# Vector-engine evacuation of the MLP up-projection chunks, rescheduled within the shared MLP body

A Trainium2 kernel in raw Bass, reviewed for correctness before it was run.

## The reference

~~~python
import math
import jax, jax.numpy as jnp
from jax import lax
import numpy as np
D_MODEL = 2048
BATCH = 1
SEQ = 256
DEPTH = 1
GRID_W = 64
CTX_LEN = 256
N_MIXERS = 3
N_MOD = 6
MLP_HIDDEN = 4 * D_MODEL
NORM_EPS = 1e-6
FNET_GROUPS = 8
FNET_GROUP_DIM = D_MODEL // FNET_GROUPS
HGRN_EXPAND = 128
HGRN_HEADS = D_MODEL // HGRN_EXPAND
HGRN_DK = HGRN_EXPAND
HGRN_DV = D_MODEL // HGRN_HEADS
HGRN_F = HGRN_HEADS * HGRN_DK
HGRN_CHUNK = 16
DIFF_HEAD_DIM = 128
DIFF_HEADS = D_MODEL // (2 * DIFF_HEAD_DIM)
DIFF_V_DIM = 2 * DIFF_HEAD_DIM
Q_BLOCK = 128
ROPE_BASE = 10000.0
F32 = jnp.float32
def rms_norm(x, g):
    xf = x.astype(F32)
    y = xf * lax.rsqrt(jnp.mean(xf * xf, axis=-1, keepdims=True) + NORM_EPS)
    return (y * g.astype(F32)).astype(x.dtype)
def modulate(h, shift, scale):
    return h * (1 + scale) + shift
def sqrelu_mlp(h, w1, w2):
    return jnp.square(jax.nn.relu(h @ w1)) @ w2
def axial_rope_tables(n_tokens, dim):
    rows = n_tokens // GRID_W
    row = jnp.broadcast_to(jnp.arange(rows)[:, None], (rows, GRID_W)).reshape(-1).astype(F32)
    col = jnp.broadcast_to(jnp.arange(GRID_W)[None, :], (rows, GRID_W)).reshape(-1).astype(F32)
    n_freq = dim // 4
    inv = ROPE_BASE ** (-jnp.arange(n_freq, dtype=F32) / n_freq)
    ang = jnp.concatenate([row[:, None] * inv, col[:, None] * inv], axis=-1)
    return jnp.cos(ang), jnp.sin(ang)
def apply_rope(x, cos, sin):
    xf = x.astype(F32)
    x1, x2 = jnp.split(xf, 2, axis=-1)
    return jnp.concatenate([x1 * cos - x2 * sin, x1 * sin + x2 * cos], axis=-1).astype(x.dtype)
def fourier_mix(h):
    B, L, D = h.shape
    hg = h.astype(F32).reshape(B, L, FNET_GROUPS, FNET_GROUP_DIM)
    return jnp.fft.fftn(hg, axes=(1, 3)).real.reshape(B, L, D).astype(h.dtype)
def hgrn_lower_bounds(p):
    cs = jnp.cumsum(jax.nn.softmax(p.astype(F32), axis=0), axis=0)
    return cs - cs[0:1]
def chunk_gla(q, k, v, logf, s0):
    B, H, L, dk = q.shape
    C = HGRN_CHUNK
    N = L // C
    r = lambda t: jnp.moveaxis(t.astype(F32).reshape(B, H, N, C, t.shape[-1]), 2, 0)
    bcum = jnp.cumsum(logf.astype(F32).reshape(B, H, N, C, dk), axis=3)
    xs = (r(q), r(k), r(v), jnp.moveaxis(bcum, 2, 0))
    mask = jnp.tril(jnp.ones((C, C), dtype=bool))[:, :, None]
    def step(s, inp):
        qc, kc, vc, bc = inp
        bl = bc[:, :, -1:, :]
        decay = jnp.exp(jnp.where(mask, bc[:, :, :, None, :] - bc[:, :, None, :, :], -jnp.inf))
        a = jnp.einsum('bhtd,bhsd,bhtsd->bhts', qc, kc, decay)
        o = jnp.einsum('bhts,bhsv->bhtv', a, vc) + jnp.einsum('bhtd,bhdv->bhtv', qc * jnp.exp(bc), s)
        s = jnp.exp(bl[:, :, 0, :])[..., None] * s + jnp.einsum('bhsd,bhsv->bhdv', kc * jnp.exp(bl - bc), vc)
        return s, o
    s_final, o = lax.scan(step, s0.astype(F32), xs)
    return jnp.moveaxis(o, 0, 2).reshape(B, H, L, v.shape[-1]), s_final
def hgrn2_mixer(h_lat, h_ctx, w_in, lb, gnorm, w_out, ctx_out):
    lb = lb.reshape(2, HGRN_HEADS, HGRN_DK)
    def project(h):
        B, L, _ = h.shape
        q, zf, zb, v, g = jnp.split(h @ w_in, [HGRN_F, 2 * HGRN_F, 3 * HGRN_F, 3 * HGRN_F + D_MODEL], axis=-1)
        hd = lambda t: t.reshape(B, L, HGRN_HEADS, -1).transpose(0, 2, 1, 3)
        return hd(q), hd(zf), hd(zb), hd(v), hd(g)
    def forget(z, lbd):
        zf = z.astype(F32)
        l = lbd[None, :, None, :]
        logf = jnp.logaddexp(jnp.log(l), jnp.log1p(-l) + jax.nn.log_sigmoid(zf))
        key = (1 - l) * jax.nn.sigmoid(-zf)
        return logf, key
    def readout(o, g, dtype):
        B, H, L, _ = o.shape
        y = rms_norm(o, gnorm) * jax.nn.silu(g.astype(F32))
        return y.transpose(0, 2, 1, 3).reshape(B, L, H * HGRN_DV).astype(dtype) @ w_out
    flip = lambda t: jnp.flip(t, axis=2)
    qc, zfc, zbc, vc, gc = project(h_ctx)
    ql, zfl, zbl, vl, gl = project(h_lat)
    s0 = jnp.zeros((qc.shape[0], HGRN_HEADS, HGRN_DK, HGRN_DV), F32)
    lfc, kfc = forget(zfc, lb[0])
    o_cf, s_f = chunk_gla(qc, kfc, vc, lfc, s0)
    lfl, kfl = forget(zfl, lb[0])
    o_lf, _ = chunk_gla(ql, kfl, vl, lfl, s_f)
    lbc, kbc = forget(zbc, lb[1])
    o_cb, s_b = chunk_gla(flip(qc), flip(kbc), flip(vc), flip(lbc), s0)
    lbl, kbl = forget(zbl, lb[1])
    o_lb, _ = chunk_gla(flip(ql), flip(kbl), flip(vl), flip(lbl), s_b)
    y_lat = readout(o_lf + flip(o_lb), gl, h_lat.dtype)
    y_ctx = readout(o_cf + flip(o_cb), gc, h_ctx.dtype) if ctx_out else None
    return y_lat, y_ctx
def diff_core(q, k, v, lam):
    s = jnp.einsum('bhmqd,bhmkd->bhmqk', q, k).astype(F32) * (DIFF_HEAD_DIM ** -0.5)
    p = jax.nn.softmax(s, axis=-1)
    a = p[:, :, 0] - lam * p[:, :, 1]
    return jnp.einsum('bhqk,bhkv->bhqv', a.astype(v.dtype), v)
def diff_attention(h_lat, h_ctx, w_qkv, lam_p, subln, w_out, lambda_init, cos, sin, ctx_out):
    def project(h):
        B, L, _ = h.shape
        q, k, v = jnp.split(h @ w_qkv, 3, axis=-1)
        q = q.reshape(B, L, DIFF_HEADS, 2, DIFF_HEAD_DIM).transpose(0, 2, 3, 1, 4)
        k = k.reshape(B, L, DIFF_HEADS, 2, DIFF_HEAD_DIM).transpose(0, 2, 3, 1, 4)
        v = v.reshape(B, L, DIFF_HEADS, DIFF_V_DIM).transpose(0, 2, 1, 3)
        return q, k, v
    def merge(o, dtype):
        B, H, L, _ = o.shape
        o = rms_norm(o, subln) * (1 - lambda_init)
        return o.transpose(0, 2, 1, 3).reshape(B, L, H * DIFF_V_DIM).astype(dtype) @ w_out
    lp = lam_p.astype(F32)
    lam = jnp.exp(jnp.sum(lp[0] * lp[1])) - jnp.exp(jnp.sum(lp[2] * lp[3])) + lambda_init
    q_c, k_c, v_c = project(h_ctx)
    q_l, k_l, v_l = project(h_lat)
    q_l, k_l = apply_rope(q_l, cos, sin), apply_rope(k_l, cos, sin)
    k_all = jnp.concatenate([k_c, k_l], axis=3)
    v_all = jnp.concatenate([v_c, v_l], axis=2)
    B, H, _, L, d = q_l.shape
    nb = L // Q_BLOCK
    q_blocks = jnp.moveaxis(q_l.reshape(B, H, 2, nb, Q_BLOCK, d), 3, 0)
    o_blocks = lax.map(lambda qb: diff_core(qb, k_all, v_all, lam), q_blocks)
    o_l = jnp.moveaxis(o_blocks, 0, 2).reshape(B, H, L, DIFF_V_DIM)
    y_lat = merge(o_l, h_lat.dtype)
    y_ctx = merge(diff_core(q_c, k_c, v_c, lam), h_ctx.dtype) if ctx_out else None
    return y_lat, y_ctx
def first_inputs(seed: int = 0) -> dict:
    key = jax.random.key(seed)
    ks = jax.random.split(key, 20)
    n_slot = lambda m: len(range(m, DEPTH, N_MIXERS))
    n_a, n_b, n_c = n_slot(0), n_slot(1), n_slot(2)
    D = D_MODEL
    nrm = lambda k, shape, s: jax.random.normal(k, shape, F32) * s
    return {
        'x': nrm(ks[0], (BATCH, SEQ, D), 1.0),
        'c': nrm(ks[1], (BATCH, D), 1.0),
        'ctx': nrm(ks[2], (BATCH, CTX_LEN, D), 1.0),
        'c_ctx': nrm(ks[3], (D,), 1.0),
        'w_mod': nrm(ks[4], (DEPTH, D, N_MOD * D), D ** -0.5),
        'b_mod': nrm(ks[5], (DEPTH, N_MOD * D), 0.01),
        'norm_g': 1.0 + nrm(ks[6], (DEPTH, 4, D), 0.02),
        'w_mlp_in': nrm(ks[7], (DEPTH, D, MLP_HIDDEN), D ** -0.5),
        'w_mlp_out': nrm(ks[8], (DEPTH, MLP_HIDDEN, D), MLP_HIDDEN ** -0.5),
        'fnet_w_out': nrm(ks[9], (n_a, D, D), D ** -0.5),
        'hgrn_w_in': nrm(ks[10], (n_b, D, 3 * HGRN_F + 2 * D), D ** -0.5),
        'hgrn_lb': nrm(ks[11], (DEPTH, 2, HGRN_F), 0.1),
        'hgrn_gnorm': 1.0 + nrm(ks[12], (n_b, HGRN_DV), 0.02),
        'hgrn_w_out': nrm(ks[13], (n_b, D, D), D ** -0.5),
        'diff_w_qkv': nrm(ks[14], (n_c, D, 3 * D), D ** -0.5),
        'diff_lambda': nrm(ks[15], (n_c, 4, DIFF_HEAD_DIM), 0.1),
        'diff_subln': 1.0 + nrm(ks[16], (n_c, DIFF_V_DIM), 0.02),
        'diff_w_out': nrm(ks[17], (n_c, D, D), D ** -0.5),
    }
def first_block(x, c, ctx, c_ctx, w_mod, b_mod, norm_g, w_mlp_in, w_mlp_out, fnet_w_out, hgrn_w_in, hgrn_lb, hgrn_gnorm, hgrn_w_out, diff_w_qkv, diff_lambda, diff_subln, diff_w_out):
    L = x.shape[1]
    cos, sin = axial_rope_tables(L, DIFF_HEAD_DIM)
    lower_bounds = hgrn_lower_bounds(hgrn_lb)
    silu_c = jax.nn.silu(c)
    silu_cc = jax.nn.silu(c_ctx)
    for i in range(DEPTH):
        mixer, slot = i % N_MIXERS, i // N_MIXERS
        ctx_out = i < DEPTH - 1
        ctx_in = ctx_out or mixer != 0
        sh1, sc1, g1, sh2, sc2, g2 = jnp.split((silu_c @ w_mod[i] + b_mod[i])[:, None, :], N_MOD, axis=-1)
        h_lat = modulate(rms_norm(x, norm_g[i, 0]), sh1, sc1)
        h_ctx = None
        if ctx_in:
            csh1, csc1, cg1, csh2, csc2, cg2 = jnp.split(silu_cc @ w_mod[i] + b_mod[i], N_MOD, axis=-1)
            h_ctx = modulate(rms_norm(ctx, norm_g[i, 0]), csh1, csc1)
        if mixer == 0:
            y_lat = fourier_mix(h_lat) @ fnet_w_out[slot]
            y_ctx = fourier_mix(h_ctx) @ fnet_w_out[slot] if ctx_out else None
        elif mixer == 1:
            y_lat, y_ctx = hgrn2_mixer(h_lat, h_ctx, hgrn_w_in[slot], lower_bounds[i], hgrn_gnorm[slot], hgrn_w_out[slot], ctx_out)
        else:
            lambda_init = 0.8 - 0.6 * math.exp(-0.3 * i)
            y_lat, y_ctx = diff_attention(h_lat, h_ctx, diff_w_qkv[slot], diff_lambda[slot], diff_subln[slot], diff_w_out[slot], lambda_init, cos, sin, ctx_out)
        x = x + g1 * rms_norm(y_lat, norm_g[i, 1])
        x = x + g2 * rms_norm(sqrelu_mlp(modulate(rms_norm(x, norm_g[i, 2]), sh2, sc2), w_mlp_in[i], w_mlp_out[i]), norm_g[i, 3])
        if ctx_out:
            ctx = ctx + cg1 * rms_norm(y_ctx, norm_g[i, 1])
            ctx = ctx + cg2 * rms_norm(sqrelu_mlp(modulate(rms_norm(ctx, norm_g[i, 2]), csh2, csc2), w_mlp_in[i], w_mlp_out[i]), norm_g[i, 3])
    return x
CHUNK = 64
HEAD_DIM = 128
N_HEADS_SB = 8
N_HEADS_FOX = 8
W_SB = N_HEADS_SB * HEAD_DIM
W_FOX = N_HEADS_FOX * HEAD_DIM
MIX_WIDTH = W_SB + W_FOX
IN_COLS = 3 * W_SB + 3 * W_FOX + N_HEADS_FOX
D_FF = 4 * D_MODEL
EPS = 1e-6
def rmsnorm(x, g):
    xf = x.astype(jnp.float32)
    var = jnp.mean(xf * xf, axis=-1, keepdims=True)
    return (xf * lax.rsqrt(var + EPS) * g.astype(jnp.float32)).astype(x.dtype)
def head_rmsnorm(o, g):
    of = o.astype(jnp.float32)
    of = of * lax.rsqrt(jnp.mean(of * of, axis=-1, keepdims=True) + EPS)
    b, h, s, d = o.shape
    of = jnp.transpose(of, (0, 2, 1, 3)).reshape(b, s, h * d)
    return (of * g.astype(jnp.float32)).astype(o.dtype)
def split_heads(t, n_heads):
    b, s, _ = t.shape
    return jnp.transpose(t.reshape(b, s, n_heads, HEAD_DIM), (0, 2, 1, 3))
def stick_breaking_attention(q, k, v):
    seq = q.shape[2]
    scale = HEAD_DIM ** -0.5
    outs = []
    for i in range(seq // Q_BLOCK):
        end = (i + 1) * Q_BLOCK
        qb = q[:, :, i * Q_BLOCK:end]
        kb = k[:, :, :end]
        vb = v[:, :, :end]
        z = jnp.einsum('bhqd,bhkd->bhqk', qb, kb).astype(jnp.float32) * scale
        t_pos = i * Q_BLOCK + jnp.arange(Q_BLOCK)
        s_pos = jnp.arange(end)
        causal = s_pos[None, :] < t_pos[:, None]
        log_beta = jax.nn.log_sigmoid(z)
        log_keep = jnp.where(causal, jax.nn.log_sigmoid(-z), 0.0)
        rest = lax.cumsum(log_keep, axis=3, reverse=True) - log_keep
        a = jnp.where(causal, jnp.exp(log_beta + rest), 0.0)
        outs.append(jnp.einsum('bhqk,bhkd->bhqd', a.astype(v.dtype), vb))
    return jnp.concatenate(outs, axis=2)
def forgetting_attention(q, k, v, log_f):
    seq = q.shape[2]
    scale = HEAD_DIM ** -0.5
    c = lax.cumsum(log_f.astype(jnp.float32), axis=2)
    outs = []
    for i in range(seq // Q_BLOCK):
        end = (i + 1) * Q_BLOCK
        qb = q[:, :, i * Q_BLOCK:end]
        kb = k[:, :, :end]
        vb = v[:, :, :end]
        z = jnp.einsum('bhqd,bhkd->bhqk', qb, kb).astype(jnp.float32) * scale
        z = z + c[:, :, i * Q_BLOCK:end, None] - c[:, :, None, :end]
        t_pos = i * Q_BLOCK + jnp.arange(Q_BLOCK)
        s_pos = jnp.arange(end)
        causal = s_pos[None, :] <= t_pos[:, None]
        p = jax.nn.softmax(jnp.where(causal, z, -jnp.inf), axis=-1)
        outs.append(jnp.einsum('bhqk,bhkd->bhqd', p.astype(v.dtype), vb))
    return jnp.concatenate(outs, axis=2)
def second_inputs(seed: int = 0) -> dict:
    key = jax.random.key(seed)
    ks = jax.random.split(key, 12)
    f32 = jnp.float32
    x = jax.random.normal(ks[0], (BATCH, SEQ, D_MODEL), f32)
    g_attn = 1.0 + 0.05 * jax.random.normal(ks[1], (DEPTH, D_MODEL), f32)
    w_in = jax.random.normal(ks[2], (DEPTH, D_MODEL, IN_COLS), f32) * D_MODEL ** -0.5
    b_f = jax.random.uniform(ks[3], (DEPTH, N_HEADS_FOX), f32, 1.0, 4.0)
    g_out_sb = 1.0 + 0.05 * jax.random.normal(ks[4], (DEPTH, W_SB), f32)
    g_out_fox = 1.0 + 0.05 * jax.random.normal(ks[5], (DEPTH, W_FOX), f32)
    w_out = jax.random.normal(ks[6], (DEPTH, MIX_WIDTH, D_MODEL), f32) * MIX_WIDTH ** -0.5
    g_mlp = 1.0 + 0.05 * jax.random.normal(ks[7], (DEPTH, D_MODEL), f32)
    w_up = jax.random.normal(ks[8], (DEPTH, D_MODEL, D_FF), f32) * D_MODEL ** -0.5
    w_down = jax.random.normal(ks[9], (DEPTH, D_FF, D_MODEL), f32) * D_FF ** -0.5
    g_final = 1.0 + 0.05 * jax.random.normal(ks[10], (D_MODEL,), f32)
    return {"x": x, "g_attn": g_attn, "w_in": w_in, "b_f": b_f,
            "g_out_sb": g_out_sb, "g_out_fox": g_out_fox, "w_out": w_out,
            "g_mlp": g_mlp, "w_up": w_up, "w_down": w_down, "g_final": g_final}
def second_block(x, g_attn, w_in, b_f, g_out_sb, g_out_fox, w_out, g_mlp, w_up, w_down, g_final):
    o0 = 3 * W_SB
    o1 = o0 + 3 * W_FOX
    for l in range(DEPTH):
        h = rmsnorm(x, g_attn[l])
        proj = jnp.einsum('bsd,de->bse', h, w_in[l])
        qa = split_heads(proj[..., 0:W_SB], N_HEADS_SB)
        ka = split_heads(proj[..., W_SB:2 * W_SB], N_HEADS_SB)
        va = split_heads(proj[..., 2 * W_SB:o0], N_HEADS_SB)
        qf = split_heads(proj[..., o0:o0 + W_FOX], N_HEADS_FOX)
        kf = split_heads(proj[..., o0 + W_FOX:o0 + 2 * W_FOX], N_HEADS_FOX)
        vf = split_heads(proj[..., o0 + 2 * W_FOX:o1], N_HEADS_FOX)
        f_logit = proj[..., o1:].astype(jnp.float32) + b_f[l].astype(jnp.float32)
        log_f = jnp.transpose(jax.nn.log_sigmoid(f_logit), (0, 2, 1))
        o_sb = stick_breaking_attention(qa, ka, va)
        o_fox = forgetting_attention(qf, kf, vf, log_f)
        mixed = jnp.concatenate([head_rmsnorm(o_sb, g_out_sb[l]),
                                 head_rmsnorm(o_fox, g_out_fox[l])], axis=-1)
        x = x + jnp.einsum('bse,ed->bsd', mixed, w_out[l])
        h2 = rmsnorm(x, g_mlp[l])
        u = jax.nn.relu(jnp.einsum('bsd,df->bsf', h2, w_up[l]))
        x = x + jnp.einsum('bsf,fd->bsd', u * u, w_down[l])
    return rmsnorm(x, g_final)
def setup_inputs(seed=0):
    out = dict(first_inputs(seed))
    for name, value in second_inputs(seed + 1).items():
        if name != "x":
            out[name + "_2"] = value
    return out
def reference(
    x, c, ctx, c_ctx, w_mod, b_mod, norm_g, w_mlp_in, w_mlp_out, fnet_w_out, hgrn_w_in, hgrn_lb,
    hgrn_gnorm, hgrn_w_out, diff_w_qkv, diff_lambda, diff_subln, diff_w_out, g_attn_2, w_in_2,
    b_f_2, g_out_sb_2, g_out_fox_2, w_out_2, g_mlp_2, w_up_2, w_down_2, g_final_2,
):
    x = first_block(
        x, c, ctx, c_ctx, w_mod, b_mod, norm_g, w_mlp_in, w_mlp_out, fnet_w_out, hgrn_w_in,
        hgrn_lb, hgrn_gnorm, hgrn_w_out, diff_w_qkv, diff_lambda, diff_subln, diff_w_out,
    )
    return second_block(
        x, g_attn_2, w_in_2, b_f_2, g_out_sb_2, g_out_fox_2, w_out_2, g_mlp_2, w_up_2, w_down_2,
        g_final_2,
    )
_drawn_inputs = setup_inputs
def setup_inputs(seed=0):
    import zlib
    import numpy as np
    out = dict(_drawn_inputs(seed))
    spreads = {}
    factors = {'b_mod': 3.573}
    for name, (base, spread) in spreads.items():
        noise = np.random.default_rng([zlib.crc32(name.encode()), seed]).standard_normal(out[name].shape)
        drawn = base * np.exp(spread * noise) if base else spread * noise
        out[name] = __import__('jax').numpy.asarray(drawn.astype(out[name].dtype))
    for name, factor in factors.items():
        out[name] = (out[name] * factor).astype(out[name].dtype)
    return out
~~~

## The kernel before

This version deadlocked:

~~~text
DeadlockException: Deadlock detected!
simulate(): machine quiescent with 39 timeline(s) still parked — deadlock:
  core 0 I-10535: parked on SemWait { wait: SyncWait { sync_type: semaphore, id: 105, ant_name: Some("high_ready"), wait_mode: sem_ge_reg, wait_value: None, wait_reg: Some("DVE_tmp_10532") }, receive_overhead_ns: 7 }
  core 0 I-12464: parked on SemWait { wait: SyncWait { sync_type: semaphore, id: 104, ant_name: Some("raw_used"), wait_mode: sem_ge_reg, wait_value: None, wait_reg: Some("SP_tmp_429") }, receive_overhead_ns: 0 }
  core 0 I-12558: parked on DeviceAcquire { device: Engine { engine: DVE, component: WAIT_STAGE }, role: OTHER, parts: DeviceParts { mask: 65535, mode: 0 } }
  core 0 I-1346: parked on SemWait { wait: SyncWait { sync_type: semaphore, id: 127, ant_name: Some("mod_read"), wait_mode: sem_ge_imm, wait_value: Some(6), wait_reg: None }, receive_overhead_ns: 8 }
  core 0 I-2267: parked on DeviceAcquire { device: Engine { engine: PE, component: WAIT_STAGE }, role: OTHER, parts: DeviceParts { mask: 65535, mode: 0 } }
  core 0 I-2267: parked on SemWait { wait: SyncWait { sync_type: semaphore, id: 106, ant_name: Some("low_first"), wait_mode: sem_ge_reg, wait_value: None, wait_reg: Some("PE_tmp_2264") }, receive_overhead_ns: 29 }
  core 0 I-2268: parked on DeviceAcquire { device: Engine { engine: PE, component: WAIT_STAGE }, role: OTHER, parts: DeviceParts { mask: 65535, mode: 0 } }
[cut]
~~~

Parts that the change does not touch are left out, as marked.

~~~python
from collections import defaultdict
from contextlib import ExitStack, contextmanager
import numpy as np
import concourse.bass as bass
from concourse import mybir
P = 128
SEQ = 256
D = 2048
TT = SEQ // P
KT = D // P
CW = 512
NC = D // CW
HALVES = KT // 2
LEAD = 4
RAW = 4
QUARTERS = 4
HD = 128
HEADS = 8
GH = 4
GROUPS = 4
EPS = 1e-6
GROUP_DIM = 256
FG = D // GROUP_DIM
MASKED = -1e30
C_ID, C_GE, C_LE, C_ONE, C_SB, C_FOX = 0, 128, 256, 384, 512, 896
C_ALL = 1280
V_C, V_G0, V_G2, V_GA, V_GM, V_GO = (KT * i for i in range(6))
V_ALL = 6 * KT
GATE_AHEAD = 15
FNET_AFTER = range(2, 14)
SEQ_AHEAD = 5
GATE_ROWS = 10
SHIFT_AT = GATE_AHEAD + len(FNET_AFTER) - KT
MOD_AFTER = (2, 5, 8, 11, 14, 18, 22, 26)
MOD_LOOPS = KT // len(MOD_AFTER)
TURN_BANKS = (4, 5, 6, 7, 0, 1, 2, 3)
SLOTS = {5: (("z", 0),), 7: (("z", 1), ("mid", 0)), 10: (("z", 2), ("mid", 1), ("out", 0)),
         13: (("z", 3), ("mid", 2), ("out", 1)), 15: (("mid", 3), ("out", 2)), 18: (("out", 3),),
         21: (("turn", 0),), 23: (("turn", 1),)}
LAST_SLOTS = {0: (("z", 0),), 1: (("z", 1),), 2: (("mid", 0),), 3: (("z", 2), ("mid", 1), ("out", 0)),
              5: (("z", 3), ("mid", 2), ("out", 1)), 7: (("mid", 3), ("out", 2)), 8: (("out", 3),),
              10: (("turn", 0), ("turn", 1))}
OUT_ORDER = [(0, 0), (0, 1), (0, 2), (1, 0), (1, 1), (1, 2), (0, 3), (1, 3)] + \
            [(c, j) for c in (2, 3) for j in range(4)]
PLAIN_TURNS = {15: 0, 17: 1, 25: 2}
# ... lines 46 to 73 left out
def program(nc, x, c_in, w_mod, b_mod, norm_g, w_mlp_in, w_mlp_out, fnet_w, g_attn, w_in, b_f,
# ... lines 75 to 77 left out
    ACT = mybir.ActivationFunctionType
    ALU = mybir.AluOpType
    AX = mybir.AxisListType
    ctx = ExitStack()
    with ctx:
        def sb(name, shape, dtype=f32):
            return ctx.enter_context(nc.sbuf_tensor(name, shape, dtype))
        def sem(name):
            return ctx.enter_context(nc.semaphore(name))
# ... lines 87 to 127 left out
        ps = ctx.enter_context(nc.psum_tensor("ps", [P, 8, CW], f32))
        def lin(n):
            return ps[:, 2 * (n % 2):2 * (n % 2) + 2, :]
        def side(b):
            return ps[:, 4 + b, :]
        def grown(c):
            return ps[:, 4 - 4 * (c % 2):8 - 4 * (c % 2), :]
        def shrunk(c):
# ... lines 136 to 147 left out
        gated_last = scr[:, 0:TT * CW].rearrange("p (t n) -> p t n", t=TT)
        z_low = scr[:, 0:4 * SEQ].rearrange("p (b n) -> p b n", b=4)
        hidden = scr[:, 4 * SEQ:8 * SEQ].rearrange("p (b n) -> p b n", b=4)
        tables = extra[:, :].rearrange("p (t n) -> p t n", t=2)
# ... lines 152 to 183 left out
        summed = sem("summed")
        up_half, up_taken, up_ready = sem("up_half"), sem("up_taken"), sem("up_ready")
        t_high, t_low = sem("t_high"), sem("t_low")
        xn_ready, n_posed = sem("xn_ready"), sem("n_posed")
# ... lines 188 to 315 left out
        def _(eng):
# ... lines 317 to 338 left out
            def half_up(c, hh):
# ... lines 340 to 346 left out
                for b in range(4):
                    dst = grown(c)[:, b, :]
                    for kk in range(2):
                        k = 2 * hh + kk
# ... lines 351 to 400 left out
            def mlp(start, stop, mods=()):
# ... lines 402 to 404 left out
                with t.loop(eng, start, stop, half=64, chunk=32, raw=32 + len(mods), summed=NC, up=NC, t=NC):
                    for c in range(NC):
# ... lines 407 to 411 left out
                        else:
                            eng.wait_ge(up_taken, t.at("up", -1))
                        for hh in range(HALVES):
                            if c == 0:
# ... lines 416 to 419 left out
                    for c in range(NC):
                        if c % 2 == 0:
                            eng.wait_ge(up_taken, t.at("up", -1 if c == 0 else 0))
                        for hh in range(HALVES):
                            if c == 0 and hh % 2 == 0:
# ... lines 425 to 648 left out
        def _(eng):
# ... lines 650 to 703 left out
            def mlp_body(target, mods=(), ahead=True):
                for y in range(64):
# ... lines 706 to 710 left out
                    if hh == 7:
                        t.add("done", 8)
                        eng.wait_ge(half_used, t.at("done", 0))
                        if c < NC:
                            t.add("t")
                            eng.activation(z_low, grown(c)[:, :, SEQ:2 * SEQ], ACT.Copy).then_inc(up_half, 1)
                            eng.wait_ge(up_ready, t.at("t", 0))
                            eng.activation(u_high[:, 4 * c:4 * c + 4, :], hidden, ACT.Copy).then_inc(t_high, 1)
# ... lines 719 to 838 left out
                else:
                    eng.wait_ge(mid_in, n + 1)
                    for tt, (a, b) in enumerate(((0, P), (P, 384))):
                        last = eng.activation(e[:, a:b], z[:, a:b], ACT.Exp,
                                              bias=negmax[:, tt * GH + i:tt * GH + i + 1],
                                              accum_out=psums[:, tt * GH + i:tt * GH + i + 1])
                    last.then_inc(fox_exp, 1)
            def take_middle(g, i):
                n = t.c["mid"]
                t.add("mid")
                if n >= 2:
                    eng.wait_ge(o_ready, n - 1)
                if g < 2:
                    eng.wait_ge(mid_taken, n + 1)
                    eng.activation(probs[:, n % 2, :], ew[:, n % 2, :], ACT.Exp).then_inc(probs_ready, 1)
                else:
                    eng.wait_ge(mid_ready, n + 1)
                    eng.activation(probs[:, n % 2, :], side(2)[:, 0:384], ACT.Copy).then_inc(probs_ready, 1)
            def head_root(g, i):
                if i == 3:
                    eng.wait_ge(hms_ready, g + 1)
                    eng.activation(hsd[:, :], hms[:, :], ACT.Sqrt).then_inc(hsd_ready, 1)
            def take_mixed(g, tt):
                eng.wait_ge(m_posed, 2 * g + tt + 1)
                if 2 * g + tt:
                    eng.wait_ge(m_low, 2 * g + tt)
                for b in range(4):
                    k = V_GO + 4 * g + b
                    last = eng.activation(fin[:, b * P:(b + 1) * P], side(0)[:, b * P:(b + 1) * P],
                                          ACT.Copy, scale=cols[:, k:k + 1])
                last.then_inc(m_scaled, 1)
            def attention(g, jobs):
                for job, i in jobs:
                    {"z": score_logs, "mid": take_middle, "out": head_root, "turn": take_mixed}[job](g, i)
            forget_high()
            for n in range(3 * GROUPS):
                g, r = divmod(n, 3)
                for hh in range(HALVES):
                    high_part()
                    if n == 0 and hh < 4:
                        if hh == 0:
                            eng.wait_ge(x_updated, 2 * TT * NC)
                        square_updated(2 * hh)
                        square_updated(2 * hh + 1)
                    if n == 0 and hh == 5:
                        root()
                    if hh == 7:
                        take_qkv(n)
                    if n == 1 and hh == 6:
                        forget_gate()
                    if g:
                        attention(g - 1, SLOTS.get(r * HALVES + hh, ()))
            for y, (c, j) in enumerate([o for o in OUT_ORDER for _ in range(2)]):
                high_part()
                if j == 3 and y % 2:
                    t.add("summed")
                    step_squares(xs, c, t.c["summed"])
                attention(GROUPS - 1, LAST_SLOTS.get(y, ()))
                if y in PLAIN_TURNS:
                    for tt in range(TT):
                        scale_turned(TT * PLAIN_TURNS[y] + tt, cols[:, V_GM:V_GM + KT], None)
            t.add("done", 8 * NC)
            for tt in range(TT):
                scale_turned(TT * (NC - 1) + tt, cols[:, V_GM:V_GM + KT], None)
            root()
            with t.loop(eng, 0, QUARTERS - 1, high=64, raw=32, t=NC, done=64, summed=NC,
                        squared=TT * NC):
                mlp_body(xs)
            mlp_body(xs, ahead=False)
            root()
            eng.wait_ge(rstd_ready, t.c["root"])
            eng.wait_ge(final_gained, NC)
            for part in range(2):
                piece = acc[:, 0, part * D // 2:(part + 1) * D // 2]
                eng.activation(piece, piece, ACT.Copy, scale=rstd[:, 0:1]).then_inc(final_first, 1)
        @block.vector
        def _(eng):
            t = Tally()
            def link(ins):
                ins.then_inc(vec_link, 1)
                t.add("link")
                eng.wait_ge(vec_link, t.at("link", 0))
            def low_part():
                h = t.c["low"]
                slot = t.c["raw"] % RAW
                piece = slice((h % 2) * 2 * CW, (h % 2 + 1) * 2 * CW)
                eng.wait_ge(high_ready, t.at("low", 1))
                eng.tensor_tensor(w_low[:, h % LEAD, :], raw[:, slot, piece], w_high[:, h % LEAD, :].bitcast(f32),
                                  ALU.subtract).then_inc(raw_used if h % 2 else low_first, 1)
                t.add("low")
                if h % 2:
                    t.add("raw")
            def mod_tile(v, kk):
                slot = t.c["raw"] % RAW
                eng.wait_ge(raw_loaded[slot], t.arrived())
                if t.c["raw"]:
                    eng.wait_ge(raw_used, t.at("raw", 0))
                eng.scalar_tensor_tensor(out=mod_acc(v), in0=raw[:, slot, :], scalar=silu_c[:, bass.ds(kk, 1)],
                                         in1=mod_acc(v), op0=ALU.mult, op1=ALU.add).then_inc(raw_used, 1)
                t.add("raw")
            def mod_columns(v, place):
                eng.wait_ge(mod_read, v + 1)
                col = mcol[:, place * KT:(place + 1) * KT]
                src = ps[:, 3, place * KT:(place + 1) * KT]
                if place == 0:
                    link(eng.tensor_copy(col, src))
                    eng.tensor_scalar(shift1[:, :], col, float(SEQ), None, ALU.mult).then_inc(mod_cols, 1)
                elif place == 2:
                    eng.tensor_copy(col, src).then_inc(mod_cols, 1)
                else:
                    eng.scalar_tensor_tensor(out=scale1[:, :], in0=src, scalar=1.0, in1=cols[:, V_G0:V_G0 + KT],
                                             op0=ALU.add, op1=ALU.mult).then_inc(mod_cols, 1)
            def mod_rows(v, loads):
                eng.wait_ge(mod_read, v + 1)
                eng.wait_ge(grow_in, 16 * loads)
                for j in range(NC):
                    piece = grow[:, j * CW:(j + 1) * CW]
                    ins = eng.tensor_tensor(piece, side(j), piece, ALU.mult)
                return ins
            def mean_square():
                t.add("root")
                eng.wait_ge(squared, t.c["squared"])
                link(eng.tensor_reduce(ms[:, :], ssq[:, :].rearrange("p (t c) -> p t c", t=TT), AX.X, ALU.add))
                eng.tensor_scalar(ms[:, :], ms[:, :], 1.0 / D, EPS, ALU.mult, ALU.add).then_inc(ms_ready, 1)
            def invert():
                eng.wait_ge(sd_ready, t.c["root"])
                eng.reciprocal(rstd[:, :], sd[:, :]).then_inc(rstd_ready, 1)
                eng.wait_ge(rstd_ready, t.c["root"])
            def gate(c, dst=None):
                if dst is None:
                    eng.wait_ge(squared, t.c["squared"])
                else:
                    eng.wait_ge(summed, t.c["summed"])
                piece = acc[:, :, c * CW:(c + 1) * CW]
                row = grow[:, c * CW:(c + 1) * CW].unsqueeze(1).to_broadcast([P, TT, CW])
                eng.tensor_tensor(piece if dst is None else dst, piece, row, ALU.mult).then_inc(gated, 1)
                t.add("gated")
            def update(i, last=None):
                j, tt = divmod(i, TT)
                src = acc[:, tt, j * CW:(j + 1) * CW] if last is None or j < NC - 1 else last[:, tt, :]
                piece = xs[:, tt, j * CW:(j + 1) * CW]
                if i == 0:
                    eng.wait_ge(gated, t.c["gated"])
                eng.scalar_tensor_tensor(out=piece, in0=src, scalar=rstd[:, tt:tt + 1],
                                         in1=piece, op0=ALU.mult, op1=ALU.add).then_inc(x_updated, 1)
                t.add("squared")
                t.add("updated")
            def normalize(i):
                j, tt = divmod(i, TT)
                piece = slice(j * CW, (j + 1) * CW)
                if i == 0 and t.c["updated"]:
                    eng.wait_ge(x_updated, t.c["updated"])
                eng.tensor_scalar(acc[:, tt, piece], xs[:, tt, piece], rstd[:, tt:tt + 1], None, ALU.mult)\
                   .then_inc(xn_ready, 1)
            def split_h(i):
                j, tt = divmod(i, TT)
                t.add("norm")
                src = turned[:, i % 2, :].rearrange("p (b n) -> p b n", b=4)
                high = h_high[:, 4 * j:4 * j + 4, tt * P:(tt + 1) * P]
                eng.wait_ge(n_scaled, t.c["norm"])
                eng.tensor_copy(high, src).then_inc(n_high, 1)
                eng.wait_ge(n_high, t.c["norm"])
                eng.tensor_tensor(h_low[:, 4 * j:4 * j + 4, tt * P:(tt + 1) * P], src, high.bitcast(f32),
                                  ALU.subtract).then_inc(n_low, 1)
            def add_step(target, out, c):
                eng.wait_ge(half_used, t.at("done", 0))
                piece = (acc if target is None else target)[:, :, c * CW:(c + 1) * CW]
                if target is None:
                    eng.tensor_copy(piece, out).then_inc(summed, 1)
                else:
                    eng.tensor_tensor(piece, out, piece, ALU.add).then_inc(summed, 1)
                t.add("summed")
                t.add("squared", TT)
            def add_scaled_step(target, out, c):
                eng.wait_ge(half_used, t.at("done", 0))
                for tt in range(TT):
                    piece = target[:, tt, c * CW:(c + 1) * CW]
                    last = eng.scalar_tensor_tensor(out=piece, in0=out[:, tt, :], scalar=rstd_2[:, tt:tt + 1],
                                                    in1=piece, op0=ALU.mult, op1=ALU.add)
                last.then_inc(summed, 1)
                t.add("summed")
                t.add("squared", TT)
            def gain(c):
                eng.wait_ge(summed, t.at("summed", 0))
                row = grow[:, c * CW:(c + 1) * CW].unsqueeze(1).to_broadcast([P, TT, CW])
                eng.tensor_tensor(acc[:, :, c * CW:(c + 1) * CW], xs[:, :, c * CW:(c + 1) * CW], row, ALU.mult)\
                   .then_inc(final_gained, 1)
            def mlp_body(target, q=0, mods=(), ahead=True, after=None, last=None, step=add_step):
                for y in range(64):
                    if y % HALVES == 7:
                        t.add("done", 8)
                        if y // HALVES >= NC:
                            step(target, shrunk(y // HALVES - NC), y // HALVES - NC)
                    if y == 63 and last is not None:
                        last()
                    if y < 60 or ahead:
                        low_part()
                        if t.c["low"] % 2 == 0 and (y // 2) in mods:
                            mod_tile(5, q * len(mods) + mods.index(y // 2))
                    c, hh = divmod(y, HALVES)
                    if 1 <= c <= NC and hh == 0:
                        t.add("t")
                        eng.wait_ge(up_half, t.at("t", 0))
                        eng.tensor_tensor(z_low, grown(c - 1)[:, :, 0:SEQ], z_low, ALU.add).then_inc(up_taken, 1)
                        eng.wait_ge(up_taken, t.at("t", 0))
                        eng.scalar_tensor_tensor(out=hidden, in0=z_low, scalar=0.0, in1=z_low, op0=ALU.max,
                                                 op1=ALU.mult).then_inc(up_ready, 1)
                    if 1 <= c <= NC and hh == 1:
                        eng.wait_ge(t_high, t.at("t", 0))
                        piece = slice(4 * (c - 1), 4 * c)
                        eng.tensor_tensor(u_low[:, piece, :], hidden, u_high[:, piece, :].bitcast(f32), ALU.subtract).then_inc(t_low, 1)
                    if after is not None and hh == 1 and c > NC:
                        after(c - 1 - NC)
            eng.wait_ge(vec_turned, 1)
            eng.tensor_copy(cols[:, :], side(0)[:, 0:V_ALL]).then_inc(vec_ready, 1)
            eng.wait_ge(silu_exp, 1)
            eng.wait_ge(vec_ready, 1)
            link(eng.tensor_scalar(silu_t[:, KT:2 * KT], silu_t[:, 0:KT], 1.0, None, ALU.add))
            link(eng.reciprocal(silu_t[:, 0:KT], silu_t[:, KT:2 * KT]))
            link(eng.tensor_tensor(silu_c[:, :], silu_t[:, 0:KT], cols[:, V_C:V_C + KT], ALU.mult))
            eng.wait_ge(acc_init[0], 16)
            for i in range(2 * RAW):
                mod_tile(0, i)
                if i == 2 * RAW - 2:
                    t.add("squared", TT * NC)
                    mean_square()
            invert()
            with t.loop(eng, 2, KT // RAW, raw=RAW) as q:
                for i in range(RAW):
                    mod_tile(0, q * RAW + i)
            eng.wait_ge(acc_init[1], 16)
            for i in range(2 * RAW):
                mod_tile(1, i)
                if i == 2 * RAW - 1:
                    mod_columns(0, 0)
            with t.loop(eng, 2, KT // RAW, raw=RAW) as q:
                for i in range(RAW):
                    mod_tile(1, q * RAW + i)
            eng.wait_ge(acc_init[2], 16)
            for i in range(GATE_AHEAD):
                mod_tile(2, i)
                if i == 2:
                    mod_columns(1, 1)
                g = i - (GATE_AHEAD - FG)
                if g >= 0:
                    eng.wait_ge(dft_high, g + 1)
                    eng.tensor_tensor(h_low[:, 2 * g:2 * g + 2, :],
                                      lin(g)[:, 0, :].rearrange("p (e s) -> p e s", e=2),
                                      h_high[:, 2 * g:2 * g + 2, :].bitcast(f32), ALU.subtract).then_inc(dft_low, 1)
            behind = [(2, kk) for kk in range(GATE_AHEAD, KT)] + [(3, kk) for kk in range(KT)]
            def next_tile():
                v, kk = behind.pop(0)
                if kk == 0:
                    eng.wait_ge(acc_init[v], 16)
                if (v, kk) == (4, KT - 1):
                    last_scale_tile()
                else:
                    mod_tile(v, kk)
            for y in range(-LEAD, NC * HALVES):
                if y < NC * HALVES - LEAD:
                    low_part()
                    ch = t.c["low"] // 2 - 1
                    if t.c["low"] % 2 == 0 and ch in FNET_AFTER:
                        next_tile()
                elif y < NC * HALVES - 1:
                    next_tile()
                if y < 0:
                    continue
                c, hh = divmod(y, HALVES)
                if hh == 7:
                    t.add("done", 8)
                    add_step(None, lin(c), c)
                if y == 2 * GATE_ROWS + 3:
                    mod_rows(2, 1).then_inc(mod_cols, 1)
                    eng.wait_ge(mod_cols, 3)
                elif y == 2 * GATE_ROWS + 5:
                    gate(0)
                elif y == 2 * GATE_ROWS + 7:
                    gate(1)
            def last_scale_tile():
                slot = t.c["raw"] % RAW
                eng.wait_ge(raw_loaded[slot], t.arrived())
                eng.wait_ge(raw_used, t.c["raw"])
                for part in range(4):
                    piece = slice(part * CW, (part + 1) * CW)
                    sums = mod_acc(4)[:, piece]
                    eng.scalar_tensor_tensor(out=sums, in0=raw[:, slot, piece], scalar=silu_c[:, KT - 1:KT],
                                             in1=sums, op0=ALU.mult, op1=ALU.add)\
                       .then_inc(part_summed if part < 3 else raw_used, 1)
                t.add("raw")
            behind += [(4, kk) for kk in range(KT)]
            left = len(behind)
            for i in range(left):
                next_tile()
                if i == 0:
                    gate(NC - 2)
                elif i == 1:
                    gate(NC - 1)
                    mean_square()
                elif i == 2:
                    invert()
                elif 3 <= i < 11:
                    update(i - 3)
                elif i == 12:
                    mean_square()
                elif i == 13:
                    invert()
                if 13 <= i < 17:
                    for piece in range(TT):
                        normalize(TT * (i - 13) + piece)
                if i == left - KT + 1:
                    mod_columns(3, 2)
            for part in range(4):
                piece = slice(part * KT // 4, (part + 1) * KT // 4)
                eng.wait_ge(part_read, part + 1) if part < 3 else eng.wait_ge(mod_read, 5)
                eng.scalar_tensor_tensor(out=scale2[:, piece], in0=ps[:, TURN_BANKS[4 + part], piece], scalar=1.0,
                                         in1=cols[:, V_G2:V_G2 + KT][:, piece], op0=ALU.add, op1=ALU.mult)\
                   .then_inc(part_cols if part < 3 else mod_cols, 1)
            for i in range(TT * NC):
                split_h(i)
                if i % 2:
                    low_part()
            eng.wait_ge(acc_init[5], 16)
            eng.wait_ge(acc_zero, 1)
            with t.loop(eng, 0, MOD_LOOPS, low=64, raw=32 + len(MOD_AFTER), t=NC, done=64, squared=TT * NC,
                        summed=NC) as q:
                mlp_body(acc, q, MOD_AFTER)
            mod_rows(5, 2).then_inc(mod_cols, 1)
            for q in range(MOD_LOOPS, QUARTERS - 1):
                mlp_body(acc)
            eng.wait_ge(mod_cols, 6)
            mlp_body(acc, after=gate, last=lambda: gate(NC - 1, gated_last))
            mean_square()
            invert()
            for i in range(4):
                update(i, gated_last)
            for i in range(0, TT * NC, 2):
                split_h(i)
                split_h(i + 1)
                if i < 4:
                    update(i + 4, gated_last)
                    update(i + 5, gated_last)
            def forget_low():
                eng.wait_ge(f_high, 1)
                eng.tensor_tensor(wf_low[:, :], wf[:, :], wf_high[:, :].bitcast(f32), ALU.subtract)\
                   .then_inc(f_low, 1)
            def forget_rows():
                eng.wait_ge(f_sum, 1)
                link(eng.tensor_copy(negc[:, :], side(2)[0:HEADS, 0:SEQ]))
                eng.tensor_tensor(negc[:, :], side(2)[0:HEADS, SEQ:2 * SEQ], negc[:, :], ALU.add)\
                   .then_inc(f_rows, 1)
            def forget_logit():
                eng.wait_ge(f_turned, 1)
                for tt in range(TT):
                    s = slice(tt * HEADS, (tt + 1) * HEADS)
                    last = eng.scalar_tensor_tensor(out=fl[:, s], in0=side(3)[:, s], scalar=rstd[:, tt:tt + 1],
                                                    in1=bf[:, s], op0=ALU.mult, op1=ALU.add)
                last.then_inc(f_logit, 1)
            def forget_gate():
                eng.wait_ge(f_exp, 1)
                eng.scalar_tensor_tensor(out=fl[:, :], in0=fl[:, :], scalar=0.0, in1=fe[:, :],
                                         op0=ALU.min, op1=ALU.subtract).then_inc(f_ready, 1)
            def forget_sums():
                eng.wait_ge(c_sum, 1)
                eng.tensor_scalar(negc[:, :], side(3)[0:HEADS, 0:SEQ], -1.0, None, ALU.mult)
                eng.tensor_copy(csum[:, :], side(3)[:, SEQ:SEQ + TT * HEADS]).then_inc(c_ready, 1)
            def turned_qk(n, tt):
                g, r = divmod(n, 3)
                t.add("a")
                eng.wait_ge(a_posed, t.c["a"])
                dst = (qT, kT)[r][:, g % 2, :, tt * P:(tt + 1) * P]
                eng.tensor_copy(dst, side(0).rearrange("p (h n) -> p h n", h=GH)).then_inc(a_turned, 1)
            def mask_scores(g, i):
                n = t.c["z"]
                t.add("z")
                z = zs[:, n % 2, :]
                eng.wait_ge(z_ready, n + 1)
                if n == 0:
                    eng.wait_ge(mask_in, 16)
                if g < 2:
                    eng.tensor_tensor(z, side(1)[:, 0:384], cst[:, C_SB:C_SB + 384], ALU.add).then_inc(z_taken, 1)
                    return
                head = GH * (g - 2) + i
                for tt, (a, b) in enumerate(((0, P), (P, 384))):
                    last = eng.scalar_tensor_tensor(
                        out=z[:, a:b], in0=side(1)[:, a:b], scalar=csum[:, tt * HEADS + head:tt * HEADS + head + 1],
                        in1=cst[:, C_FOX + a:C_FOX + b], op0=ALU.add, op1=ALU.add)
                last.then_inc(z_taken, 1)
                eng.wait_ge(z_taken, n + 1)
                for tt, (a, b) in enumerate(((0, P), (P, 384))):
                    last = eng.tensor_reduce(negmax[:, tt * GH + i:tt * GH + i + 1], z[:, a:b], AX.X, ALU.max,
                                             negate=True)
                last.then_inc(mid_in, 1)
            def keep_logs(g, i):
                n = t.c["z"] - 1
                if g < 2:
                    e = ew[:, n % 2, :]
                    eng.wait_ge(z_logs, n + 1)
                    eng.scalar_tensor_tensor(out=e, in0=zs[:, n % 2, :], scalar=0.0, in1=e, op0=ALU.max,
                                             op1=ALU.add).then_inc(mid_in, 1)
            def take_middle(g, i):
                n = t.c["mid"]
                t.add("mid")
                eng.wait_ge(mid_ready, n + 1)
# ... lines 1243 to 1352 left out
def kernel(x, c, ctx, c_ctx, w_mod, b_mod, norm_g, w_mlp_in, w_mlp_out, fnet_w_out, hgrn_w_in, hgrn_lb,
# ... lines 1354 to 1368 left out
    for name, a in given:
        arrays[f"in_{name}"] = a
        args.append(nc.dram_tensor(f"in_{name}", a.shape, mybir.dt.from_np(a.dtype), kind="ExternalInput").ap())
    args.append(nc.dram_tensor("out_x", (SEQ, D), mybir.dt.float32, kind="ExternalOutput").ap())
# ... lines 1373 to 1376 left out
~~~

## The change

The MLP body evacuates each up-projection chunk with two engines. Scalar copies the second half of the four PSUM banks into `z_low`; Vector adds the first half, squares the ReLU into `hidden`, and hands it back to Scalar for the high split. The change makes Vector do its part at the last half-step of the chunk, the step at which Scalar produces the copy and waits for the result. This removes the circular wait between the two engines while the weight-splitting pipeline keeps its lead of four halves.

~~~diff
--- before.py
+++ after.py
@@ -1035,12 +1035,12 @@
                         low_part()
                         if t.c["low"] % 2 == 0 and (y // 2) in mods:
                             mod_tile(5, q * len(mods) + mods.index(y // 2))
                     c, hh = divmod(y, HALVES)
-                    if 1 <= c <= NC and hh == 0:
+                    if c < NC and hh == 7:
                         t.add("t")
                         eng.wait_ge(up_half, t.at("t", 0))
-                        eng.tensor_tensor(z_low, grown(c - 1)[:, :, 0:SEQ], z_low, ALU.add).then_inc(up_taken, 1)
+                        eng.tensor_tensor(z_low, grown(c)[:, :, 0:SEQ], z_low, ALU.add).then_inc(up_taken, 1)
                         eng.wait_ge(up_taken, t.at("t", 0))
                         eng.scalar_tensor_tensor(out=hidden, in0=z_low, scalar=0.0, in1=z_low, op0=ALU.max,
                                                  op1=ALU.mult).then_inc(up_ready, 1)
                     if 1 <= c <= NC and hh == 1:
~~~

## The check

The check is the build for the chip, then a run in the instruction-level simulator with its race detector on. The run must end, and the outputs must be finite and agree with the reference within bounds. The ways it can end:

A. it passes
B. a data race: two accesses to the same memory (SBUF, PSUM or DRAM) that nothing orders, a PSUM bank conflict among them
C. a semaphore race: a wait that different increments can meet, or an increment or clear that is not ordered with a wait and can change what the wait sees
D. deadlock or hang: instructions wait on each other for ever, whether the build finds the cycle, the simulator stops, or the run times out
E. NaN or inf turns up in an output or on the way
F. wrong values: finite, but they differ from the reference by more than the check allows
G. a read of memory that was never written or still holds another tile's data, or an access out of bounds
H. the build refuses the kernel: no space, an operand or instruction that the hardware rules do not allow, or a check of the builder such as low-precision accumulation
I. the chip stops the program with an error

## The review, before the run

**The old cycle.** Scalar at `hh == 7` posts `up_half` and then blocks on `eng.wait_ge(up_ready, t.at("t", 0))`. The old Vector code served this at `y = 8, 16, 24, 32`, after that step's `low_part()`. The `low_part()` at `y = 8` waits for `high_ready` of half 12, which Scalar issues only after `up_ready`. This agrees with the report: DVE on `high_ready`, PE on `low_first`.

**The new order, first chunk.** Vector at `y = 7` runs `low_part()` for half 11, then waits `up_half >= 1`. Scalar's `high_part()` for half 11 reuses the slot of half 7 (`LEAD = 4`), so it needs PE only through half 7. The low parts of halves 0 to 7 were made before Vector's `y = 4`, so PE reaches that point.

Scalar then passes `half_used`, copies `z_low` and posts `up_half`. Vector posts `up_taken` and `up_ready`, and Scalar goes on. Nothing in this chain asks for half 8. It does require Scalar's `high_part()` to precede its `hh == 7` block. Those lines are left out, but the attention loops and Vector's own body have that order.

**Mod tiles.** At `y = 23`, `y // 2 = 11` is in `MOD_AFTER`, so `mod_tile` sits between `low_part()` and the new wait. It needs a loaded raw slot and Vector's own `raw_used`, neither of which depends on `up_ready`.

**Counts.** The new condition `c < NC and hh == 7` fires at `y = 7, 15, 23, 31`: four `t` per body, matching `t=NC` in the loops and Scalar's four. Each of `up_half`, `up_taken`, `up_ready`, `t_high` and `t_low` still rises once per chunk. The unchanged split at `y = 9, 17, 25, 33` still sees `t` equal to the chunk just handled. Chunk 3 is served at `y = 31`, and `y = 39` is excluded.

**PSUM.** The index moved correctly from `grown(c - 1)` to `grown(c)`. Even chunks use banks 4–7 and odd chunks 0–3. Scalar's read ends before `up_half`, Vector's before `up_taken`, and PE may meanwhile fill only the other four banks. PE's reuse waits on `up_taken`; in the down phase the thresholds are 3 for `c == 0` and 4 for `c == 2`, which fits banks last held by chunks 2 and 3.

**`z_low` and `hidden`.** Scalar's write precedes Vector's in-place add through `up_half`. Vector's read after write is covered by its own `up_taken` wait. Scalar's next overwrite follows `up_ready`. `hidden` is read by Scalar, then by Vector at `8c+9`, and rewritten by Vector at `8c+15`. Scalar's read is ordered by the `t_high` wait, and Vector's own read precedes in program order with completed Vector waits between. `gated_last` shares bytes with `z_low` but is written at `y == 63`, after the last use at `y == 31`.

**`u_high`, `u_low`.** Old values are read by the previous quarter's down phase. Scalar writes after `half_used` of a later up half, and PE runs in order. Vector writes after `t_high`. Down `c == 0` needs chunk 3 at half 38, and Vector makes it at `y = 33`, so there is no late producer.

**Numerics and operands.** `max(z, 0) * z` is the squared ReLU. Shapes stay `[128, 4, 256]` on both sides, with one PSUM input to the Vector add. The Trainium skill's "PSUM — Partial Sum Buffer" allows one PSUM tensor input per Vector instruction and warns about engines sharing a bank and quadrant; both rules are kept.

**Least trusted place.** The rest of this evacuation path has not yet run to its end: PE's `up_taken` and `t_low` waits and the second MLP are partly left out. A second fault could appear there, but the visible counts agree.

A 0.69, B 0.08, C 0.03, D 0.09, E 0.01, F 0.06, G 0.02, H 0.01, I 0.01

Forecast: A

## The result

The version passed the check. It also gave the right result on a Trainium2 chip.

## Why

**The earlier run fits this cause.** Four `low_part()` calls for the MLP's own halves precede the first body: the `split_h` loop calls it once for every second of its eight trips. So Vector's `low_part()` at step `y` makes half `y + 4`.

In the old order Scalar stood at `y = 7`, inside `eng.wait_ge(up_ready, t.at("t", 0))`. Its high part for half 12 comes later in its code, at `y = 8`. Vector stood at `y = 8`, in `low_part()`, at `eng.wait_ge(high_ready, t.at("low", 1))` for half 12. The instruction that posts `up_ready` came later in that same step.

Each engine waited for something behind the other's wait. The report shows the DVE wait on `high_ready`, and a PE wait on `low_first` that follows from it. Its printed part is cut, names no wait on `up_ready` and gives these thresholds as registers, so Scalar's place and the step numbers come from the code.

**Why the new order ends.** At `y = 7` Vector's `low_part()` makes half 11, whose high part Scalar makes in its own step 7. Vector then waits for `up_half`. Scalar posts that after `half_used`, which needs PE through half 7, and Vector made low half 7 at `y = 3`.

Vector then posts `up_taken` and `up_ready`, and Scalar leaves its block. No high part behind Scalar's wait is needed. Scalar's `high_part()` must come before that block for this to hold. The line is left out, but the opposite order would leave Vector's half 11 waiting behind `up_ready`, and the run ended.

**Counts.** `c < NC and hh == 7` is true at `y = 7, 15, 23, 31`: four times, as the old condition was at 8, 16, 24 and 32. The tally `t=NC` in the loops therefore still fits. The split at `hh == 1` reads the tally at 9, 17, 25 and 33, two steps after each new place and before the next increment.

Keeping the old `1 <= c <= NC` with `hh == 7` would have fired at 15, 23, 31 and 39. The count per body stays four, but chunk 0 gets no `up_ready` in time, because Vector's step-8 `low_part()` again comes first. This is not run.

**Banks.** Vector now reads `grown(c)`. Had the index stayed `c - 1`, step 7 would have read `grown(-1)`. Since `-1 % 2` is 1 in Python, that is banks 0–3, where PE builds chunk 1, while chunk 0 sits in 4–7. That would give wrong values or a bank conflict (not run).

Scalar's PSUM read is ordered before Vector's by `.then_inc(up_half, 1)` and the Vector wait. Both read the same four banks, so this semaphore also keeps the two engines apart.

**Shared scratch.** Vector's in-place add on `z_low` follows Scalar's copy through `up_half`. The next instruction reads `z_low` only after `eng.wait_ge(up_taken, t.at("t", 0))`. Scalar overwrites `z_low` for the next chunk only after it has passed `up_ready`.

`hidden` is rewritten eight steps later, after Vector's `t_high` wait has shown that Scalar's read is done. `gated_last` covers exactly the 1024 elements of `z_low`, but it is written at `y == 63`, long after step 31.

**The interleaved mod tile.** Of `MOD_AFTER`, only 11 falls on an `hh == 7` step, `y = 23`. That tile waits for its load and for Vector's own `raw_used`, neither of which visibly depends on `up_ready`.

**Not settled.** PE's tally of `up`, `shrunk`, `Tally` and `high_part` are left out. The passing run with the race detector on covers them as a whole. It does not show which single wait each one rests on.

## On a chip

A simulator pass fixes one timing. According to the Trainium skill's "PSUM — Partial Sum Buffer", the hardware does not hold back two engines that touch one bank and quadrant together, so a chip run is what tests the `up_half` and `up_taken` handover under real timing. Here the chip run was right as well; that this handover keeps Scalar and Vector apart rests on the code.

## The review in hindsight

The forecast of A was right. The step that decided it was placing the old wait against its holder: "served this at `y = 8, 16, 24, 32`, after that step's `low_part()`", with half 12 made by Scalar only after `up_ready`. The review then repeated the trace at `y = 7` and found that half 11 is the last high part needed there.

It also checked the two companions of the move: four firings per body, and `grown(c)` in place of `grown(c - 1)`.

One phrase is loose: "Nothing in this chain asks for half 8" holds for PE's progress only, since Vector's and Scalar's parts in the same step handle half 11. The conclusion does not change. It said openly that Scalar's order inside step 7 was an inference from left-out lines.

## What to carry to other kernels

When one engine blocks for a reply in the middle of a software pipeline, list what the replying engine must get through before it answers, and check that none of it is made after the block. When a handover is moved to another loop step, recompute its condition, its chunk index and its tally together: here the count stayed at four per body, while the index had to shift by one. An earlier deadlock report whose parked waits match the traced cycle supports the trace; whether the move opens another cycle or a race has to be checked separately.
